# A change to a kernel

A Trainium2 kernel in raw Bass. Each change is traced through the code before it is run; then its result is given, and at the end why.

## The inputs

From the reference program:

~~~python
D_MODEL = 1024
BATCH = 1
SEQ = 1024
DEPTH = 1
DEC_BATCH = 1
DEC_SEQ = 32
PAST_LEN = 1024
CHUNK = 64
N_HEADS = 16
N_KV_HEADS = 4
HEAD_DIM = 64
GROUP = N_HEADS // N_KV_HEADS
WINDOW = 128
N_BACK_CHUNKS = WINDOW // CHUNK
D_ATTN = N_HEADS * HEAD_DIM
D_KV = N_KV_HEADS * HEAD_DIM
D_LRU = D_MODEL
N_LRU_BLOCKS = 16
LRU_BLOCK = D_LRU // N_LRU_BLOCKS
LRU_C = 8.0
LRU_CONV_W = 4
D_FF = 3 * D_MODEL
FFN_CONV_W = 3
N_BRANCH = 2
D_IN = 2 * D_LRU + D_ATTN + 2 * D_KV + N_BRANCH * D_MODEL
IN_SPLITS = [D_LRU, 2 * D_LRU, 2 * D_LRU + D_ATTN, 2 * D_LRU + D_ATTN + D_KV, 2 * D_LRU + D_ATTN + 2 * D_KV]
EPS = 1e-6
NEG = -1e30
kernel_name = "hawk_swa_sink_convffn_stream"
~~~

The reference program's inputs, by name, type and shape:

~~~text
x_prompt: float32 [1, 1024, 1024]
x_sample: float32 [1, 32, 1024]
state_lru_conv: float32 [1, 1, 3, 1024]
state_lru_h: float32 [1, 1, 1024]
cache_k: float32 [1, 1, 128, 4, 64]
cache_v: float32 [1, 1, 128, 4, 64]
state_ffn_conv: float32 [1, 1, 2, 3072]
g_mix: float32 [1, 1024]
w_in: float32 [1, 1024, 5632]
b_gate: float32 [1, 2048]
w_lru_conv: float32 [1, 4, 1024]
b_lru_conv: float32 [1, 1024]
w_lru_a: float32 [1, 16, 64, 64]
b_lru_a: float32 [1, 1024]
w_lru_i: float32 [1, 16, 64, 64]
b_lru_i: float32 [1, 1024]
lru_lambda: float32 [1, 1024]
g_q: float32 [1, 64]
g_k: float32 [1, 64]
attn_sink: float32 [1, 16]
w_br_lru: float32 [1, 1024, 1024]
w_br_attn: float32 [1, 1024, 1024]
w_out: float32 [1, 1024, 1024]
g_ffn: float32 [1, 1024]
w_up: float32 [1, 1024, 6144]
w_ffn_conv: float32 [1, 3, 3072]
b_ffn_conv: float32 [1, 3072]
w_down: float32 [1, 3072, 1024]
~~~

## The kernel

This version passes the check below. Parts that the changes do not touch are left out, as marked.

~~~python
from contextlib import ExitStack
import concourse.bass as bass
import numpy as np
from concourse import mybir
F32 = mybir.dt.float32
F32R = mybir.dt.float32r
ACT = mybir.ActivationFunctionType
ALU = mybir.AluOpType
AXX = mybir.AxisListType.X
P = 128
DM, SEQ, DSEQ, PAD = 1024, 1024, 32, 4
NKV, HD, CHUNK, WIN = 4, 64, 64, 128
DFF = 3 * DM
KT = DM // P
# ... lines 15 to 17 left out
CHUNKS = [(0, 354), (354, 354), (708, 352)]
# ... lines 19 to 28 left out
PAIR_F = PAIR_O + KT // 2
FFN_PARTS = FT // KT
PAIRS_PER_PART = KT + KT // 2
NPAIR = PAIR_F + FFN_PARTS * PAIRS_PER_PART
NSLOT = 2 * NPAIR
def out_before(p):
    return 3 * (p if p <= PAIR_V else p - 1)
# ... lines 36 to 59 left out
class Count:
    def __init__(self, sem):
        self.sem, self.n, self.turns = sem, 0, []
    def inc(self, ins):
        ins.then_inc(self.sem, 1)
# ... lines 65 to 76 left out
def build(nc, xT, W, wab, vecs, mats, kc, vc, yT, o_lconv, o_h, o_fconv, o_kp, o_ks, o_vp, o_vs):
    ctx = ExitStack()
    with ctx:
        def sem(name):
            return ctx.enter_context(nc.semaphore(name))
        base = [(nc.sbuf_base + 63) // 64 * 64]
        end = nc.sbuf_usable_end
        def place(name, shape, dt, at=None):
            size = 4 * int(np.prod(shape[1:]))
            if at is None:
                at = base[0]
# ... lines 88 to 90 left out
        def sb(name, shape, dt=F32, at=None):
            return place(name, shape, dt, at)[0]
        FULL = [P, KT, T]
        x_hi, _ = place("x_hi", FULL, F32R)
        x_lo, _ = place("x_lo", FULL, F32R)
# ... lines 96 to 98 left out
        resid = sb("resid", FULL, F32, at_c)
        sqsum = sb("sqsum", FULL, F32, at_d)
        h_hi = sb("h_hi", FULL, F32R, at_d)
        h_lo = sb("h_lo", FULL, F32R, at_e)
        act_hi, act_lo = x_hi, x_lo
# ... lines 104 to 110 left out
        pt = sb("pt", [P, 2, 4 * P], F32, at_e + 6 * T * 4)
        kout = sb("kout", [P, 2, WIN + DSEQ], F32, at_e + (5 * T * 4 + 31) // 32 * 32)
        w_raw, w_hi, w_lo = [], [], []
        for s in range(2):
            r, at = place(f"w_raw{s}", [P, DM], F32)
            w_raw.append(r)
            w_lo.append(sb(f"w_lo{s}", [P, DM], F32R, at))
            w_hi.append(sb(f"w_hi{s}", [P, DM], F32R))
        vec = sb("vec", [P, NVEC])
        mat = sb("mat", [P, 3, P])
        ident, ones, bones = mat[:, 0, :], mat[:, 1, :], mat[:, 2, :]
        halfb = sb("halfb", [P, 4 * KT])
        lamc = sb("lamc", [P, 2, KT])
        lam_t = sb("lam_t", [P, 5, KT])
        st_lconv = sb("st_lconv", [P, KT, 2, LRU_HIST])
        st_h = sb("st_h", [P, KT, 2])
        st_fconv = sb("st_fconv", [P, FT, 2, FFN_HIST])
        negsink = sb("negsink", [P, 12])
        epsc = sb("epsc", [P, 2])
        warm = sb("warm", [P, 1])
        tr = base[0]
        gates_bytes = 3 * 1440
        GG = [sb(f"GG{i}", [P, 354], F32, tr + 1440 * i) for i in range(3)]
        U = sb("U", [P, LRU_HIST + T], F32, tr)
        base[0] += gates_bytes
        FA = sb("FA", [P, T])
        FI = sb("FI", [P, T])
        FS = sb("FS", [P, T])
        XC = [sb(f"XC{i}", [P, 354]) for i in range(3)]
        wabs = sb("wabs", [P, 2, P])
        at = [tr]
        def ta(name, shape):
            size = 4 * int(np.prod(shape[1:]))
            t = sb(name, shape, F32, at[0])
            at[0] += (size + 31) // 32 * 32
            assert at[0] <= end
# ... lines 147 to 150 left out
        prS = ta("prS", [P, 2, 2 * P])
        kcs = ta("kcs", [P, 2, WIN])
        vcs = ta("vcs", [P, 2 * P])
        rq = ta("rq", [P, 2, 2, 2 * NC + 2])
        nrq = ta("nrq", [P, 2, 2, 2 * NC + 2])
        small = [ta(f"small{i}", [P, 6, 4]) for i in range(2)]
        at = [tr]
        GB = ta("GB", [P, FFN_HIST + T])
        GC = [ta(f"GC{i}", [P, 354]) for i in range(3)]
        GV = [ta(f"GV{i}", [P, 354]) for i in range(3)]
        at = [tr]
# ... lines 162 to 170 stand in the diff
        def V(name, i=0, n=1):
            a, _ = VEC[name]
            return vec[:, a + i:a + i + n]
        def VD(name, i, n=1):
            a, _ = VEC[name]
            return vec[:, bass.ds(i + a, n)]
        def row(t, k, c0, cn):
            if isinstance(k, int):
                return t[:, k, c0:c0 + cn]
            return t[:, bass.ds(k, 1), c0:c0 + cn].rearrange("p a n -> p (a n)")
# ... lines 181 to 187 stand in the diff
        s_cache = sem("cache_loaded")
        s_xres = [sem(f"residual_x_loaded{k}") for k in range(2)]
        s_wab = sem("lru_gate_weights_loaded")
        wx_loaded, wy_loaded = sem("wx_loaded"), sem("wy_loaded")
        wx_ready, wy_ready = sem("wx_ready"), sem("wy_ready")
        w_hi_done = sem("w_hi_done")
        x_done, y_done = sem("x_done"), sem("y_done")
        x_act, y_act = sem("x_freed_by_act"), sem("y_freed_by_act")
        x_dve, y_dve = sem("x_freed_by_dve"), sem("y_freed_by_dve")
        act_c, dve_c = sem("act_chain"), sem("dve_chain")
        s_eps, s_exp_lam, s_lamc = sem("eps_set"), sem("exp_lambda"), sem("lambda_ready")
        n_sq, n_acc, n_ps, n_rt, n_dg, n_bc, n_f32, n_hi, n_lo = (
            sem(f"norm_{x}") for x in ("squares", "summed", "psum", "root", "diagonals", "broadcast", "f32", "hi", "lo"))
        n_rbc = sem("norm_factor_copied")
        m2_hi, m2_lo = sem("sum_of_branches_hi"), sem("sum_of_branches_lo")
        f_act = sem("ffn_gated")
        h_ps, h_rt, h_rdy = (sem(f"heads_norm_{x}") for x in ("psum", "root", "ready"))
        a_sink = sem("att_sink_less_top")
        v_done, v_free = sem("v_done"), sem("v_freed")
        a_kc, a_qs, a_qrt, a_S, a_stat, a_exp, a_nrm, a_T, a_ev, a_O, a_hi, a_lo = (
            sem(f"att_{x}") for x in ("cached_k_scaled", "q_sums", "q_roots", "scores", "stats", "exp", "normalised", "transposed",
                                      "p_copied", "out", "hi", "lo"))
        r_fix, r_x0, r_xc, r_ps, r_tanh, r_in, r_sqa, r_om, r_root, r_h, r_z, r_hi, r_lo = (
            sem(f"lru_{x}") for x in ("history", "x0", "xc", "psum", "tanh", "inputs", "a_squared", "one_minus_a2", "root", "h",
                                      "z", "hi", "lo"))
        m_mrg, m_hi, m_lo = sem("merged"), sem("merged_hi"), sem("merged_lo")
        f_fix, f_c0, f_conv, f_gelu, f_hi, f_lo = (
            sem(f"ffn_{x}") for x in ("history", "c0", "conv", "gelu", "hi", "lo"))
        s_out = sem("outputs_stored")
        s_own = [sem(f"own_{x}") for x in ("pool", "pe", "act")]
# ... lines 218 to 242 left out
        SUMS_BANK, SUMS_COL = (6, 3), (0, 2 * P)
# ... lines 244 to 252 left out
        def fill_of(g):
            if g < Q1_BLOCKS:
                p0, first, n = PAIR_Q1, sum(Q1_STEPS[:g]), Q1_STEPS[g]
            elif g < BLOCKS - 1:
# ... lines 257 to 261 left out
            for i in range(first, first + n):
                c = chunk_of(p0, i // KT)
                if not work or work[-1][0] != c:
                    work.append((c, []))
                work[-1][1].append(i % KT)
            return work
        def filled_in(g):
            return [c for c, ks in fill_of(g) if ks[-1] == KT - 1]
        LAST_CHUNKS = [chunk_of(PAIR_G, c) for c in range(3 * G_TILES + 1, 3 * KT)]
        @block.sync
        def _(sp):
            sp.dma_start(vec[:, :], vecs).then_inc(s_vec, 16)
            sp.dma_start(w_raw[0][:, :], W[0]).then_inc(wx_loaded, 16)
            for n, (c0, cn) in enumerate(CHUNKS):
                for h in range(2):
                    kk = slice(h * KT // 2, (h + 1) * KT // 2)
                    sp.dma_start(resid[:, kk, c0:c0 + cn], xT[kk, :, c0:c0 + cn].rearrange("k p n -> p k n")).then_inc(s_x[2 * n + h], 16)
# ... lines 279 to 285 stand in the diff
            sp.wait_ge(r_lo, START + 3 * KT)
            sp.dma_start(o_lconv, st_lconv[:, :, :, :]).then_inc(s_out, 16)
            sp.dma_start(o_h, st_h[:, :, :]).then_inc(s_out, 16)
            sp.wait_ge(f_lo, 3 * FT)
            sp.dma_start(o_fconv, st_fconv[:, :, :, :]).then_inc(s_out, 16)
            for k in range(KT):
                sp.wait_ge(x_dve if k % 2 == 0 else y_dve, (X_END if k % 2 == 0 else Y_END) - 3 * (KT // 2 - 1 - k // 2))
                sp.dma_start(yT[k], resid[:, k, :]).then_inc(s_out, 16)
# ... lines 294 to 303 stand in the diff
                    pool.wait_ge(w_hi_done, p * 2 + (s + 1))
                    nc.gpsimd.tensor_tensor(w_lo[s][:, :], w_raw[s][:, :], w_hi[s][:, :].bitcast(F32), ALU.subtract).then_inc(ready, 1)
# ... lines 306 to 323 stand in the diff
            def tile(s, i, p0, hi, lo, free=None, freed=None, before=None, after=None):
                pe.wait_ge(wx_ready if s == 0 else wy_ready, i + (p0 + 1))
                for n, (c0, cn) in enumerate(CHUNKS):
                    if free is not None:
                        pe.wait_ge(free, freed + (n - 2))
                    chunk(s, n, hi, lo, None if before is None else lambda k: before(n, k))
                    if after is not None:
                        after(n)
            def loop_tiles(p0, trips, hix, lox, hiy, loy, fx, x0, fy, y0):
                with pe.Fori(0, trips) as i:
                    tile(0, i, p0, hix, lox, fx, i * 3 + x0)
                    tile(1, i, p0, hiy, loy, fy, i * 3 + y0)
            def last_row(sem_, value):
                def before(n, k):
                    if k == KT - 1:
                        pe.wait_ge(sem_, value + (n + 1))
                return before
            def norm_sums(n):
                pe.wait_ge(n_acc, START + n + 1)
                if n:
                    pe.wait_ge(n_dg, n)
                for b, (_, off) in enumerate(NORM_BLOCKS[3 * n:3 * n + 3]):
                    c0, at = CHUNKS[n][0] + off, 6 * n + 2 * b
                    last = nc.tensor.matmul(bank[6][:, at:at + 2], nacc[:, c0:c0 + P], ones[:, 0:2], start=True, stop=True)
                last.then_inc(n_ps, 1)
            def norm_spread(n):
                pe.wait_ge(n_dg, n + 1)
                if n:
                    pe.wait_ge(n_rbc, n)
                for b, (_, off) in enumerate(NORM_BLOCKS[3 * n:3 * n + 3]):
                    last = nc.tensor.matmul(bank[7][:, off:off + P], ones, dg[:, 3 * n + b, :], start=True, stop=True)
                last.then_inc(n_bc, 1)
            def unscaled(s, n, beside=None):
                def before(k):
                    if s == 0:
                        pe.wait_ge(x_rlo, KT * n + k + 1)
                    if beside is not None:
                        beside(k)
                chunk(s, n, x_hi, x_lo, before)
            pe.wait_ge(s_zero, 1)
# ... lines 364 to 372 left out
            def v_half(tt, s):
                t0 = tt * P if tt < SEQ // P else T - P
                to = bank[tt % 6]
                for k in range(4 * s, 4 * s + 4):
                    for j, (w, x) in enumerate(((w_hi, x_hi), (w_hi, x_lo), (w_lo, x_hi))):
                        last = nc.tensor.matmul(to[:, 0:2 * P], x[:, k, t0:t0 + P], w[s][:, (k % 4) * 2 * P:(k % 4 + 1) * 2 * P],
                                                start=(k == 0 and j == 0), stop=(k == KT - 1 and j == 2))
                return last
            def query_sums(a, b):
                for u in range(units_of(b)):
                    t0 = SMP if b == NC else b * CHUNK + u * DSEQ
                    sq = q_sq[a][:, t0:t0 + DSEQ, :].rearrange("p t r -> p (t r)")
                    at = SUMS_COL[a] + 2 * (2 * b + u)
                    last = nc.tensor.matmul(bank[SUMS_BANK[a]][:, at:at + 2], sq, bones[:, 0:P:HD], start=True, stop=True)
                if b == NC:
                    last.then_inc(a_qs, 1)
            def scores(g):
# ... lines 390 to 396 left out
                lo = max(0, b - 2) * CHUNK
                for u in range(units_of(b)):
                    for e in range(2):
                        rows = slice(64 * e, 64 * e + 64)
                        q = queries(q_rows[a], e, b, u)
                        if b == NC:
                            nc.tensor.matmul(bank[4 + e][:, 0:DSEQ], q, kG[a][rows, SMP:T], start=True, stop=True)
                            last = nc.tensor.matmul(bank[4 + e][:, DSEQ:DSEQ + WIN], q, kcs[rows, a, :], start=True, stop=True)
                        else:
                            n = keys_of(b)[1]
                            last = nc.tensor.matmul(bank[4 + e][:, u * 192:u * 192 + n], q, kG[a][rows, lo:lo + n], start=True, stop=True)
                last.then_inc(a_S, 1)
            def transposes(g):
# ... lines 410 to 413 left out
                for i, (c0, kn, _) in enumerate(groups_of(b)):
                    for v in range(2 * units_of(b)):
                        last = nc.tensor.transpose(bank[6 + i][0:kn, v * P:v * P + P], pr_of(b)[:, v, c0:c0 + kn], ident)
                last.then_inc(a_T, 1)
            def product(g):
# ... lines 419 to 424 left out
                for e in range(2):
                    ch = slice(a * P + 64 * e, a * P + 64 * e + 64)
                    for i, (_, kn, m) in enumerate(groups):
                        v = vcs[0:kn, ch] if m is None else vtok[0:kn, m, ch]
                        last = nc.tensor.matmul(bank[3][64 * e:64 * e + 64, 0:n], v, pt[0:kn, i, e * n:e * n + n],
                                                start=(i == 0), stop=(i == len(groups) - 1))
                last.then_inc(a_O, 1)
            def beside(s, p, n, ks):
                if ks[0] == 0:
                    if n == 0:
                        pe.wait_ge(wx_ready if s == 0 else wy_ready, p + 1)
                    if s == 1:
                        pe.wait_ge(x_act, out_before(p) + n + 1)
                    elif p == PAIR_Q1:
                        pe.wait_ge(v_free, 7 + n)
                    else:
                        pe.wait_ge(y_act, out_before(p) + n - 2)
                chunk(s, n, x_hi, x_lo, to=n, ks=ks)
            def fill(work):
                for (s, p, n), ks in work:
                    beside(s, p, n, ks)
            pe.wait_ge(wx_ready, 1)
            unscaled(0, 0)
            pe.wait_ge(wy_ready, 1)
            unscaled(1, 0)
            unscaled(0, 1)
            unscaled(0, 2)
# ... lines 452 to 463 stand in the diff
                    key_sum(0, 1)
                elif (n, k) == (1, 0):
                    key_sum(0, 2)
# ... lines 467 to 477 stand in the diff
            for tt in range(6):
                pe.wait_ge(*((x_act, out_before(2) + tt + 1) if tt < 3 else (y_act, out_before(2) + tt - 2)))
                v_half(tt, 0)
            pe.wait_ge(wy_ready, PAIR_V + 1)
            for tt in range(3):
                v_half(tt, 1).then_inc(v_done, 1)
            pe.wait_ge(h_rt, 6)
            for tt in range(6, 9):
                pe.wait_ge(v_free, tt - 5)
                v_half(tt, 0).then_inc(x_done, 1)
                if tt == 6:
# ... lines 489 to 493 left out
            v_half(6, 1).then_inc(y_done, 1)
            pe.wait_ge(v_free, 6)
            scores(0)
            for tt in range(7, 9):
                v_half(tt, 1).then_inc(y_done, 1)
            (s, p, n), ks = fill_of(0)[0]
            beside(s, p, n, ks[:6])
            scores(1)
            transposes(0)
            beside(s, p, n, ks[6:])
            fill(fill_of(0)[1:])
            for g in range(1, BLOCKS):
# ... lines 506 to 509 left out
                if g in SUMS_AT:
                    pe.wait_ge(x_act, out_before(PAIR_G))
                    pe.wait_ge(y_act, out_before(PAIR_G))
# ... lines 513 to 522 left out
            tile(0, 0, PAIR_B, c_hi, d_lo, y_act, out_before(PAIR_B))
            tile(1, 0, PAIR_B, c_hi, d_lo)
            loop_tiles(PAIR_B + 1, KT // 2 - 1, c_hi, d_lo, c_hi, d_lo, x_dve, X_DVE["B"] + 3, y_dve, Y_DVE["B"] + 3)
            def gated(p0, stage, between=None, second=None, before=None):
                xa, ya, xd = X_ACT[stage], Y_ACT[stage], X_DVE[stage]
                tile(0, 0, p0, x_hi, x_lo, x_act, xa)
                if between is not None:
                    between()
                tile(1, 0, p0, x_hi, x_lo, y_act, ya, before=second)
                pe.wait_ge(x_act, xa + 3)
                if before is not None:
                    pe.wait_ge(r_lo, START + 3 * (KT - 1))
                tile(0, 0, p0 + 1, c_hi, d_lo, before=before)
                tile(1, 0, p0 + 1, x_hi, x_lo, y_act, ya + 3)
                with pe.Fori(0, KT - 3) as i:
                    tile(0, i, p0 + 2, c_hi, d_lo, x_dve, i * 3 + (xd + 3))
                    tile(1, i, p0 + 2, x_hi, x_lo, y_act, i * 3 + (ya + 6))
                tile(0, 0, p0 + KT - 1, c_hi, d_lo, x_dve, xd + 3 * (KT - 2))
                tile(1, 0, p0 + KT - 1, c_hi, d_lo, y_act, ya + 3 * (KT - 1))
# ... lines 542 to 547 left out
            tile(0, 0, PAIR_R, x_hi, x_lo, x_dve, X_DVE["G0"])
# ... lines 549 to 565 left out
            def second_norm(n, k):
                if k == KT - 1:
                    pe.wait_ge(m2_lo, 3 * (KT - 1) + n + 1)
                if (n, k) == (0, KT - 1):
                    pe.wait_ge(n_acc, START + 3 + 3 * KT)
                    for m, (c0, _) in enumerate(CHUNKS):
                        for b, (_, off) in enumerate(NORM_BLOCKS[3 * m:3 * m + 3]):
                            at = 2 * (3 * m + b)
                            last = nc.tensor.matmul(bank[6][:, at:at + 2], nacc[:, c0 + off:c0 + off + P], ones[:, 0:2], start=True, stop=True)
                    last.then_inc(n_ps, 1)
                elif n == 2 and k in (0, KT // 2):
                    second_spread(k // (KT // 2))
            def second_spread(m):
# ... lines 579 to 581 left out
                for b, (_, off) in enumerate(NORM_BLOCKS[3 * m:3 * m + 3]):
                    last = nc.tensor.matmul(bank[7 - m % 2][:, off:off + P], ones, dg[:, 3 * m + b, :], start=True, stop=True)
                last.then_inc(n_bc, 1)
            def up(f, j, before=None, second=None):
                pair = f * PAIRS_PER_PART + j
                tile(0, pair, PAIR_F, h_hi, h_lo, x_dve, f * (UP + DOWN) + j * 3 + X_DVE["F"], before=before)
                tile(1, pair, PAIR_F, h_hi, h_lo, y_dve, f * (UP + DOWN) + j * 3 + Y_DVE["F"], before=second)
            def down(f):
                pe.wait_ge(f_lo, f * (3 * KT) + 3 * (KT - 1))
                pe.sem_inc(s_own[1], 1)
                with pe.Fori(0, KT // 2) as j:
                    pair = f * PAIRS_PER_PART + j
                    tile(0, pair, PAIR_F + KT, act_hi, act_lo, x_dve, f * (UP + DOWN) + j * 3 + (X_DVE["F"] + UP),
                         before=last_row(f_lo, f * (3 * KT) + 3 * (KT - 1)))
# ... lines 596 to 598 left out
            with pe.Fori(0, KT - 1) as j:
                up(0, j + 1)
            down(0)
            with pe.Fori(0, FFN_PARTS - 1) as i:
                f = i + 1
                with pe.Fori(0, KT) as j:
# ... lines 605 to 607 left out
        def _(act):
            A = nc.scalar.activation
            def wait(sem_, value):
                act.wait_ge(sem_, value)
                act.sem_inc(s_own[2], 1)
            def norm_root(n):
                act.wait_ge(n_ps, n + 1)
                A(nst[:, 0, 6 * n:6 * n + 6], bank[6][:, 6 * n:6 * n + 6], ACT.Sqrt, bias=epsc[:, 0:1], scale=1.0 / DM).then_inc(n_rt, 1)
            def norm_copy(n):
                c0, cn = CHUNKS[n]
                act.wait_ge(n_bc, n + 1)
                A(rbc[:, c0:c0 + cn], bank[7][:, 0:cn], ACT.Copy).then_inc(n_rbc, 1)
            def unscaled_hi(n, h):
                c0, cn = CHUNKS[n]
                act.wait_ge(s_x[2 * n + h], 16)
                for k in range(4 * h, 4 * h + 4):
                    A(x_hi[:, k, c0:c0 + cn], resid[:, k, c0:c0 + cn], ACT.Copy, scale=V("g_mix", k)).then_inc(x_rhi, 1)
            def scaled_hi(n):
                c0, cn = CHUNKS[n]
                act.wait_ge(y_done, 3 + n + 1)
                for k in range(KT):
                    act.wait_ge(n_f32, KT * n + k + 1)
                    A(x_hi[:, k, c0:c0 + cn], resid[:, k, c0:c0 + cn], ACT.Copy).then_inc(n_hi, 1)
# ... lines 631 to 635 left out
            act.sem_inc(r_tanh, START)
            act.wait_ge(s_eps, 1)
            A(warm[:, :], epsc[:, 0:1], ACT.Sqrt)
            act.wait_ge(wx_loaded, 16)
            A(w_hi[0][:, :], w_raw[0][:, :], ACT.Copy).then_inc(s_w0, 1)
# ... lines 641 to 644 left out
            def head_copy(s, p, n):
                c0, cn = CHUNKS[n]
                act.wait_ge(x_done if s == 0 else y_done, 3 * p + n + 1)
                A((kG[s] if p == 0 else q_rows[0][:, :, s])[:, c0:c0 + cn], bank[3 * s + n][:, 0:cn], ACT.Copy).then_inc(x_act if s == 0 else y_act, 1)
            for n in (1, 2):
                for h in range(2):
                    unscaled_hi(n, h)
            head_copy(0, 0, 0)
            head_copy(1, 0, 0)
            squares(1)
            head_copy(0, 0, 1)
            norm_root(0)
            squares(2)
# ... lines 658 to 678 stand in the diff
                c0, cn = CHUNKS[n]
                act.wait_ge(x_done if s == 0 else y_done, 3 * p + n + 1)
                A(to[:, c0:c0 + cn], bank[b][:, 0:cn], ACT.Copy)
                A(square[:, c0:c0 + cn], bank[b][:, 0:cn], ACT.Square).then_inc(x_act if s == 0 else y_act, 1)
            def key_root(a, c):
                c0, cn = CHUNKS[c]
                m = 3 * a + c
                act.wait_ge(h_ps, m + 1)
                if m > 2:
                    act.wait_ge(h_rdy, m - 2)
                A(irms[:, c0:c0 + cn], bank[6 + m % 2][:, 0:cn], ACT.Sqrt, bias=epsc[:, 0:1], scale=1.0 / HD).then_inc(h_rt, 1)
            def v_out(tt):
                act.wait_ge(*((v_done, tt + 1) if tt < 6 else (y_done, 3 * PAIR_V + tt - 5)))
                A(vtok[:, tt, :], bank[tt % 6][:, 0:2 * P], ACT.Copy).then_inc(v_free, 1)
# ... lines 693 to 696 left out
            def exps(g):
                a, b = block_of(g)
                act.wait_ge(a_stat, g + 1)
                sm, (at, keys), nu = small[g % 2], keys_of(b), 2 * units_of(b)
                for v in range(nu):
                    e, u = (v // 2, v % 2) if nu == 4 else (v, 0)
                    A(pr_of(b)[:, v, at:at + keys], bank[4 + e][:, u * 192:u * 192 + keys], ACT.Exp,
# ... lines 704 to 706 left out
            def att_hi(g):
# ... lines 708 to 710 left out
                A(c_hi[:, 4 * a:4 * a + 4, columns(b)], bank[3][:, 0:4 * cn].rearrange("p (t r) -> p r t", r=4),
                  ACT.Copy).then_inc(a_hi, 1)
            def gate_out(s, p, n):
                c0, cn = CHUNKS[n]
                j = GATES[2 * (p - PAIR_G) + s]
                act.wait_ge(x_done if s == 0 else y_done, 3 * p + n + 1)
                A(merged[:, j, c0:c0 + cn], bank[n][:, 0:cn], ACT.Tanh, bias=halfb[:, KT + j:KT + j + 1],
                  scale=0.5).then_inc(x_act if s == 0 else y_act, 1)
            def head_squares(p, s_):
                for n, (c0, cn) in enumerate(CHUNKS):
                    to, square = (kG[s_], k_sq[s_]) if p == 0 else (q_rows[0][:, :, s_], q_sq[0][:, :, s_])
                    act.wait_ge(h_scl, 6 * p + 3 * s_ + n + 1)
                    A(square[:, c0:c0 + cn], to[:, c0:c0 + cn], ACT.Square).then_inc(h_sqd, 1)
            def last_queries(s_):
                for n in range(3):
                    head_out(s_, 2, n, q_rows[0][:, :, 2 + s_], q_sq[0][:, :, 2 + s_], 3 * s_ + n)
# ... lines 727 to 780 left out
            def first_gate(p0, half0):
                for n, (c0, cn) in enumerate(CHUNKS):
                    act.wait_ge(x_done, 3 * p0 + n + 1)
                    A(GG[n][:, 0:cn], bank[n][:, 0:cn], ACT.Tanh, bias=halfb[:, half0:half0 + 1], scale=0.5).then_inc(x_act, 1)
            def gates(p0, half0, stage):
                def gate(i, n):
                    cn = CHUNKS[n][1]
                    wait(y_done, i * 3 + (3 * p0 + n + 1))
                    wait(x_dve, i * 3 + (X_DVE[stage] + n + 1))
                    A(GG[n][:, 0:cn], bank[3 + n][:, 0:cn], ACT.Tanh, bias=halfb[:, cols(i + (half0 + 1), 1)],
                      scale=0.5).then_inc(y_act, 1)
                def merged_hi(k):
                    act.wait_ge(m_mrg, 3 * k + 3)
                    A(row(x_hi, k, 0, T), row(merged, k, 0, T), ACT.Copy, scale=0.5).then_inc(m_hi, 1)
# ... lines 795 to 797 left out
                act.wait_ge(y_done, 3 * (p0 + KT - 1))
# ... lines 799 to 806 left out
            def lru_u(j, n):
                c0, cn = CHUNKS[n]
                wait(x_done, j * 3 + (3 * PAIR_R + n + 1))
                A(U[:, LRU_HIST + c0:LRU_HIST + c0 + cn], bank[n][:, 0:cn], ACT.Copy).then_inc(x_act, 1)
# ... lines 811 to 828 left out
            def lru_gelu(j):
                for n, (c0, cn) in enumerate(CHUNKS):
                    wait(y_done, j * 3 + (3 * PAIR_R + n + 1))
                    A(row(sqsum, j, c0, cn), bank[3 + n][:, 0:cn], ACT.Gelu_apprx_tanh).then_inc(y_act, 1)
            def lru_hi(j):
                for n, (c0, cn) in enumerate(CHUNKS):
                    wait(r_z, j * 3 + (n + 1))
                    A(row(c_hi, j, c0, cn), FA[:, c0:c0 + cn], ACT.Copy).then_inc(r_hi, 1)
# ... lines 837 to 872 left out
            for n, (c0, cn) in enumerate(CHUNKS):
                act.wait_ge(m_mrg, 3 * (KT - 1) + n + 1)
                A(row(x_hi, KT - 1, c0, cn), row(merged, KT - 1, c0, cn), ACT.Copy, scale=0.5).then_inc(m_hi, 1)
            act.wait_ge(y_done, 3 * PAIR_O)
# ... lines 877 to 880 left out
            def h_parts(i, s, n):
                (c0, cn), free, freed = CHUNKS[n], (x_dve, y_dve)[s], (X_DVE, Y_DVE)[s]["O"]
                wait(free, i * 3 + (freed + n + 1))
                A(row(h_hi, i * 2 + s, c0, cn), row(resid, i * 2 + s, c0, cn), ACT.Copy, scale=VD("g_ffn", i * 2 + s)).then_inc(m2_hi, 1)
                wait(n_acc, i * 6 + (START + 3 + 3 * s + n - 5))
                A(ntmp[3 * s + n][:, 0:cn], row(resid, i * 2 + s, c0, cn), ACT.Square).then_inc(n_sq, 1)
            with act.Fori(0, KT // 2) as i:
# ... lines 888 to 891 left out
            A(nst[:, 0, :], bank[6][:, 0:2 * len(NORM_BLOCKS)], ACT.Sqrt, bias=epsc[:, 0:1], scale=1.0 / DM).then_inc(n_rt, 1)
            for n, (c0, cn) in enumerate(CHUNKS):
                act.wait_ge(n_bc, 3 + n + 1)
                A(rbc[:, c0:c0 + cn], bank[7 - n % 2][:, 0:cn], ACT.Copy).then_inc(n_rbc, 1)
            with act.Fori(0, FFN_PARTS) as f:
                with act.Fori(0, KT) as j:
# ... lines 898 to 906 left out
                    for n, (c0, cn) in enumerate(CHUNKS):
                        wait(f_act, ft * 3 + (3 + n + 1))
                        A(row(act_hi, j, c0, cn), GV[n][:, 0:cn], ACT.Copy).then_inc(f_hi, 1)
        @block.vector
        def _(dve):
# ... lines 912 to 916 left out
            def norm_scale(n):
# ... lines 918 to 920 left out
                D.tensor_scalar(m, bank[6][:, 6 * n:6 * n + 6], -0.5 / DM, -0.5 * EPS, ALU.mult, ALU.add)
                link(D.tensor_tensor(t, y, y, ALU.mult))
                link(D.tensor_tensor(t, t, m, ALU.mult))
                link(D.scalar_tensor_tensor(y, t, 1.5, y, ALU.add, ALU.mult))
                for b in range(3):
                    last = D.tensor_scalar(dg[:, 3 * n + b, :], ident, y[:, 2 * b:2 * b + 1], None, ALU.mult)
                last.then_inc(n_dg, 1)
            def unscaled_lo(n, ks=range(KT)):
                c0, cn = CHUNKS[n]
                for k in ks:
                    dve.wait_ge(x_rhi, KT * n + k + 1)
                    D.scalar_tensor_tensor(x_lo[:, k, c0:c0 + cn], resid[:, k, c0:c0 + cn], V("g_mix", k),
                                           x_hi[:, k, c0:c0 + cn].bitcast(F32), ALU.mult, ALU.subtract).then_inc(x_rlo, 1)
            def norm_rows(n):
                c0, cn = CHUNKS[n]
                dve.wait_ge(n_rbc, n + 1)
                for k in range(KT):
                    D.scalar_tensor_tensor(resid[:, k, c0:c0 + cn], resid[:, k, c0:c0 + cn], V("g_mix", k),
                                           rbc[:, c0:c0 + cn], ALU.mult, ALU.mult).then_inc(n_f32, 1)
            def scaled_lo(n):
                c0, cn = CHUNKS[n]
                for k in range(KT):
                    dve.wait_ge(n_hi, KT * n + k + 1)
                    D.tensor_tensor(x_lo[:, k, c0:c0 + cn], resid[:, k, c0:c0 + cn],
                                    x_hi[:, k, c0:c0 + cn].bitcast(F32), ALU.subtract).then_inc(n_lo, 1)
            def head_scale(p, s_):
                for n, (c0, cn) in enumerate(CHUNKS):
# ... lines 948 to 953 stand in the diff
            dve.sem_inc(f_act, 3)
            dve.sem_inc(r_lo, START)
            D.memset(epsc[:, 0:1], EPS)
            D.memset(epsc[:, 1:2], HD * EPS).then_inc(s_eps, 1)
            dve.wait_ge(s_w0, 1)
            D.tensor_tensor(w_lo[0][:, :], w_raw[0][:, :], w_hi[0][:, :].bitcast(F32), ALU.subtract).then_inc(wx_ready, 1)
            def x_sums(n, h):
                c0, cn = CHUNKS[n]
                ck, r = slice(c0, c0 + cn), h * KT // 2
                dve.wait_ge(n_sq, 2 * n + h + 1)
                link(D.tensor_tensor(sqsum[:, r:r + 2, ck], sqsum[:, r:r + 2, ck], sqsum[:, r + 2:r + 4, ck], ALU.add))
                link(D.tensor_tensor(sqsum[:, r, ck], sqsum[:, r, ck], sqsum[:, r + 1, ck], ALU.add))
                if h:
                    D.tensor_tensor(nacc[:, ck], sqsum[:, 0, ck], sqsum[:, KT // 2, ck], ALU.add).then_inc(n_acc, 1)
# ... lines 968 to 970 left out
            unscaled_lo(1)
            x_sums(0, 1)
            unscaled_lo(2)
            dve.wait_ge(s_mat, 16)
            norm_scale(0)
            x_sums(1, 0)
            x_sums(1, 1)
            norm_rows(0)
            norm_scale(1)
            x_sums(2, 0)
# ... lines 981 to 990 stand in the diff
            link(D.tensor_scalar(negsink[:, :], V("sink_p", 0, 12), -1.0, None, ALU.mult))
            def key_norm(a, c):
                c0, cn = CHUNKS[c]
                ck = slice(c0, c0 + cn)
                dve.wait_ge(h_rt, 3 * a + c + 1)
                link(D.reciprocal(irms[:, ck], irms[:, ck]))
                link(D.scalar_tensor_tensor(kG[a][:, ck], kG[a][:, ck], V("g_k"), irms[:, ck], ALU.mult, ALU.mult))
                if c == 2:
                    D.tensor_copy(kout[:, a, 0:WIN], kG[a][:, SEQ - WIN:SEQ])
                    link(D.tensor_copy(kout[:, a, WIN:WIN + DSEQ], kG[a][:, SMP:T]))
# ... lines 1001 to 1007 left out
            def stats(g):
# ... lines 1009 to 1022 left out
                D.tensor_tensor(sm[:, 2, 0:nu], sm[:, 1, 0:nu], negsink[:, sink0:sink0 + nu], ALU.subtract).then_inc(a_sink, 1)
            def normalise(g):
                b = block_of(g)[1]
                sm, (at, keys), nu = small[g % 2], keys_of(b), 2 * units_of(b)
                dve.wait_ge(a_exp, g + 1)
                link(D.tensor_tensor(sm[:, 5, 0:nu], sm[:, 4, 0:nu], sm[:, 3, 0:nu], ALU.add))
                link(D.reciprocal(sm[:, 5, 0:nu], sm[:, 5, 0:nu]))
                for v in range(nu):
                    last = D.tensor_scalar(pr_of(b)[:, v, at:at + keys], pr_of(b)[:, v, at:at + keys], sm[:, 5, v:v + 1], None, ALU.mult)
                last.then_inc(a_nrm, 1)
            def p_out(g):
# ... lines 1034 to 1038 left out
                else:
                    for i, (_, kn, _) in enumerate(groups):
                        last = D.tensor_copy(pt[0:kn, i, 0:n], bank[6 + i][0:kn, 0:n])
                    last.then_inc(a_ev, 1)
            def att_lo(g):
# ... lines 1044 to 1047 left out
                D.tensor_tensor(d_lo[here], bank[3][:, 0:4 * cn].rearrange("p (t r) -> p r t", r=4), c_hi[here].bitcast(F32),
                                ALU.subtract).then_inc(a_lo, 1)
# ... lines 1050 to 1072 left out
            e, s_, s2, ac = (lam_t[:, i, :] for i in (1, 2, 3, 4))
# ... lines 1074 to 1086 left out
            dve.wait_ge(x_act, out_before(PAIR_B))
            dve.wait_ge(y_act, out_before(PAIR_B))
            with dve.Fori(0, KT // 2) as i:
                for s, (done, free) in enumerate(((x_done, x_dve), (y_done, y_dve))):
                    for n, (c0, cn) in enumerate(CHUNKS):
                        dve.wait_ge(done, i * 3 + (3 * PAIR_B + n + 1))
                        D.scalar_tensor_tensor(row(merged, i * 2 + s, c0, cn), row(merged, i * 2 + s, c0, cn), 1.0,
                                               bank[3 * s + n][:, 0:cn], ALU.add, ALU.mult).then_inc(free, 1)
            dve.wait_ge(s_out, 16 * 6)
            def joins(p0, stage, join, then):
                ya = Y_ACT[stage]
                def one(j, n):
                    dve.wait_ge(y_act, j * 3 + (ya + n - 2))
                    dve.wait_ge(x_done, j * 3 + (3 * p0 + 3 + n + 1))
                    join(j, n, XB, x_dve)
                dve.wait_ge(x_act, X_ACT[stage] + 3)
# ... lines 1103 to 1110 left out
            def last_join(p0, stage, join, then):
                for n in range(3):
                    dve.wait_ge(y_act, Y_ACT[stage] + 3 * (KT - 2) + n + 1)
                    dve.wait_ge(y_done, 3 * (p0 + KT - 1) + n + 1)
# ... lines 1115 to 1118 left out
            def lru_history(j):
                dve.wait_ge(x_act, j * 3 + (X_ACT["R"] + 3))
# ... lines 1121 to 1132 left out
            def lru_inputs(j, n):
# ... lines 1134 to 1136 left out
                D.scalar_tensor_tensor(FI[:, ck], FI[:, ck], 1.0, XC[n][:, 0:cn], ALU.add, ALU.mult).then_inc(r_in, 1)
                dve.wait_ge(r_sqa, j * 3 + (n + 1))
                D.scalar_tensor_tensor(FS[:, ck], FS[:, ck], 1.0, row(resid, j, c0, cn), ALU.add, ALU.mult).then_inc(r_om, 1)
            def lru_scan(j):
# ... lines 1141 to 1144 left out
                D.tensor_tensor_scan(FI[:, SMP:T], FA[:, SMP:T], FI[:, SMP:T], VD("h0", j), ALU.mult, ALU.add).then_inc(r_h, 1)
# ... lines 1146 to 1148 left out
                for n, (c0, cn) in enumerate(CHUNKS):
                    dve.wait_ge(y_act, j * 3 + (Y_ACT["R"] + n + 1))
                    D.tensor_tensor(FA[:, c0:c0 + cn], FI[:, c0:c0 + cn], row(sqsum, j, c0, cn), ALU.mult).then_inc(r_z, 1)
            def lru_lo(j):
                for n, (c0, cn) in enumerate(CHUNKS):
                    dve.wait_ge(r_hi, j * 3 + (n + 1))
                    D.tensor_tensor(row(d_lo, j, c0, cn), FA[:, c0:c0 + cn], row(c_hi, j, c0, cn).bitcast(F32),
                                    ALU.subtract).then_inc(r_lo, 1)
# ... lines 1157 to 1174 left out
            def join_lru(j, n, banks, freed):
                c0, cn = CHUNKS[n]
                D.scalar_tensor_tensor(GV[n][:, 0:cn], GG[n][:, 0:cn], 1.0, banks[n][:, 0:cn], ALU.add, ALU.mult).then_inc(freed, 1)
                dve.wait_ge(freed, Y_DVE["G0"] + n + 1 if freed is y_dve else j * 3 + (X_DVE["G0"] + n + 1))
                D.tensor_tensor(row(merged, j, c0, cn), row(merged, j, c0, cn), GV[n][:, 0:cn], ALU.add).then_inc(m_mrg, 1)
            def merged_lo(k):
                dve.wait_ge(m_hi, k + 1)
                D.scalar_tensor_tensor(row(x_lo, k, 0, T), row(merged, k, 0, T), 0.5, row(x_hi, k, 0, T).bitcast(F32),
                                       ALU.mult, ALU.subtract).then_inc(m_lo, 1)
            def last_merged_lo(n):
                c0, cn = CHUNKS[n]
                dve.wait_ge(m_hi, KT + n)
                D.scalar_tensor_tensor(row(x_lo, KT - 1, c0, cn), row(merged, KT - 1, c0, cn), 0.5,
                                       row(x_hi, KT - 1, c0, cn).bitcast(F32), ALU.mult, ALU.subtract).then_inc(m_lo, 1)
# ... lines 1189 to 1193 left out
            def h_out(i, s, n):
                (c0, cn), done, free = CHUNKS[n], (x_done, y_done)[s], (x_dve, y_dve)[s]
                dve.wait_ge(done, i * 3 + (3 * PAIR_O + n + 1))
                D.tensor_tensor(row(resid, i * 2 + s, c0, cn), bank[3 * s + n][:, 0:cn], row(sqsum, i * 2 + s, c0, cn),
                                ALU.add).then_inc(free, 1)
                dve.wait_ge(m2_hi, i * 6 + (3 * s + n + 1))
                D.scalar_tensor_tensor(row(h_lo, i * 2 + s, c0, cn), row(resid, i * 2 + s, c0, cn), VD("g_ffn", i * 2 + s),
                                       row(h_hi, i * 2 + s, c0, cn).bitcast(F32), ALU.mult, ALU.subtract).then_inc(m2_lo, 1)
                dve.wait_ge(n_sq, i * 6 + (6 + 3 * s + n + 1))
                dve.wait_ge(n_acc, i * 6 + (START + 3 + 3 * s + n - 2))
                D.tensor_tensor(nacc[:, c0:c0 + cn], nacc[:, c0:c0 + cn], ntmp[3 * s + n][:, 0:cn], ALU.add).then_inc(n_acc, 1)
# ... lines 1205 to 1215 left out
            for b in range(len(NORM_BLOCKS)):
                last = D.tensor_scalar(dg[:, b, :], ident, y[:, 2 * b:2 * b + 1], None, ALU.mult)
                if b % 3 == 2:
                    last.then_inc(n_dg, 1)
            dve.wait_ge(n_rbc, 3 + 3)
            link(D.memset(GB[:, 0:FFN_HIST], 0.0))
            with dve.Fori(0, FFN_PARTS) as f:
                ch.enter(f, 4 * KT)
                with dve.Fori(0, KT) as j:
# ... lines 1225 to 1227 left out
                    for n, (c0, cn) in enumerate(CHUNKS):
                        dve.wait_ge(x_done, p3 + (3 * PAIR_F + n + 1))
# ... lines 1230 to 1267 left out
def kernel(**inputs):
# ... lines 1269 to 1284 left out
    slots = []
# ... lines 1286 to 1297 left out
    W = np.stack(slots)
# ... lines 1299 to 1326 left out
    for name, a in (("xT", xT.reshape(KT, P, T)), ("W", W), ("wab", wab), ("vecs", vecs), ("mats", mats), ("kc", kc), ("vc", vc)):
        arrays[name] = ct(a)
        args.append(nc.dram_tensor(name, list(a.shape), F32, kind="ExternalInput").ap())
    outs = dict(yT=[KT, P, T], lconv=[P, KT, 2, LRU_HIST], h=[P, KT, 2], fconv=[P, FT, 2, FFN_HIST],
                kp=[2, P, WIN], ks=[2, P, DSEQ], vp=[WIN, 2 * P], vs=[DSEQ, 2 * P])
    for name, shape in outs.items():
        args.append(nc.dram_tensor("o_" + name, shape, F32, kind="ExternalOutput").ap())
# ... lines 1334 to 1341 left out
    def last(r_):
# ... lines 1343 to 1346 left out
~~~

## The check

Each version is built for the chip and then run in the instruction-level simulator with its race detector on. The run must end, and the outputs must be finite and agree with the reference within bounds. A version can fail by a data race, a semaphore race, a deadlock, NaN or inf, wrong values, a read of memory that it has not written, or a refusal by the build. The simulator fills memory that was never written with NaN and refuses most reads of bytes that still belong to an earlier tile.

## Change 1, to the kernel above

~~~diff
--- before.py
+++ after.py
@@ -162,9 +162,13 @@
         nacc = ta("nacc", [P, T])
         nst = ta("nst", [P, 4, 2 * len(NORM_BLOCKS)])
         dg = ta("dg", [P, len(NORM_BLOCKS), P])
+        at_n = at[0]
         ntmp = [ta(f"ntmp{i}", [P, 354]) for i in range(6)]
         rbc = ta("rbc", [P, T])
         zeros = ntmp[0]
+        early = sb("w_early", [P, DM], F32, at_n)
+        w_lo.append(sb("w_early_lo", [P, DM], F32R, at_n))
+        w_hi.append(sb("w_early_hi", [P, DM], F32R, at_n + 4 * DM))
         bankpair = [ctx.enter_context(nc.psum_tensor(f"banks{b}", [P, 2, 512], F32)) for b in range(4)]
         bank = [bankpair[b // 2][:, b % 2, :] for b in range(8)]
         XB, YB = bank[0:3], bank[3:6]
@@ -181,7 +185,8 @@
         def cols(c0, n):
             return slice(c0, c0 + n) if isinstance(c0, int) else bass.ds(c0, n)
         s_vec, s_mat = sem("tables_loaded"), sem("matrices_loaded")
-        s_zero, s_w0 = sem("zeros_set"), sem("first_weights_hi")
+        s_zero, s_w0, s_w5 = sem("zeros_set"), sem("first_weights_hi"), sem("sixth_weights_hi")
+        s_early, s_ehi, e_ready = sem("early_weights_loaded"), sem("early_weights_hi"), sem("early_weights_ready")
         x_rhi, x_rlo = sem("x_hi_unscaled"), sem("x_lo_unscaled")
         h_scl, h_sqd = sem("heads_scaled"), sem("heads_squared")
         s_x = [sem(f"x_loaded{i}") for i in range(2 * len(CHUNKS))]
@@ -279,7 +284,15 @@
                     if (n, h) == (0, 0):
                         sp.dma_start(w_raw[1][:, :], W[1]).then_inc(wy_loaded, 16)
             sp.dma_start(mat[:, :, :], mats).then_inc(s_mat, 16)
-            with sp.Fori(0, NPAIR - 1) as i:
+            sp.wait_ge(x_done, 1)
+            sp.dma_start(early[:, :], W[4]).then_inc(s_early, 16)
+            sp.wait_ge(x_done, 3)
+            sp.dma_start(w_raw[0][:, :], W[2]).then_inc(wx_loaded, 16)
+            sp.wait_ge(y_done, 3)
+            sp.dma_start(w_raw[1][:, :], W[3]).then_inc(wy_loaded, 16)
+            sp.wait_ge(y_done, 6)
+            sp.dma_start(w_raw[1][:, :], W[5]).then_inc(wy_loaded, 16)
+            with sp.Fori(2, NPAIR - 1) as i:
                 for s, (done, loaded) in enumerate(((x_done, wx_loaded), (y_done, wy_loaded))):
                     sp.wait_ge(done, i * 3 + 3)
                     sp.dma_start(w_raw[s][:, :], W[bass.ds(i * 2 + (2 + s), 1)].rearrange("a p n -> (a p) n")).then_inc(loaded, 16)
@@ -294,10 +307,10 @@
             sp.wait_ge(s_out, 16 * (6 + 3 + KT))
         @block.gpsimd
         def _(pool):
-            def split(p, slots=(0, 1)):
+            def split(p, slots=(0, 1), fewer=0):
                 for s in slots:
                     loaded, ready = ((wx_loaded, wx_ready), (wy_loaded, wy_ready))[s]
-                    pool.wait_ge(loaded, p * 16 + 16)
+                    pool.wait_ge(loaded, p * 16 + (16 if s else 16 - fewer))
                     if not isinstance(p, int):
                         pool.sem_inc(s_own[0], 1)
                     nc.gpsimd.tensor_scalar(w_hi[s][:, :], w_raw[s][:, :], 1.0, 0.0, ALU.mult, ALU.add).then_inc(w_hi_done, 1)
@@ -306,18 +319,28 @@
             nc.gpsimd.memset(zeros[:, :], 0.0).then_inc(s_zero, 1)
             pool.sem_inc(w_hi_done, 1)
             split(0, (1,))
-            with pool.Fori(0, NPAIR - 1) as i:
-                split(i + 1)
+            pool.wait_ge(s_early, 16)
+            pool.wait_ge(x_rlo, 3 * KT)
+            nc.gpsimd.tensor_scalar(w_hi[2][:, :], early[:, :], 1.0, 0.0, ALU.mult, ALU.add).then_inc(s_ehi, 1)
+            pool.wait_ge(s_ehi, 1)
+            nc.gpsimd.tensor_tensor(w_lo[2][:, :], early[:, :], w_hi[2][:, :].bitcast(F32), ALU.subtract).then_inc(e_ready, 1)
+            split(1)
+            pool.sem_inc(wx_ready, 1)
+            pool.sem_inc(w_hi_done, 2)
+            pool.wait_ge(s_w5, 1)
+            nc.gpsimd.tensor_tensor(w_lo[1][:, :], w_raw[1][:, :], w_hi[1][:, :].bitcast(F32), ALU.subtract).then_inc(wy_ready, 1)
+            with pool.Fori(2, NPAIR - 1) as i:
+                split(i + 1, fewer=16)
         @block.tensor
         def _(pe):
-            def chunk(s, n, hi, lo, before=None, to=None, ks=range(KT)):
+            def chunk(s, n, hi, lo, before=None, to=None, ks=range(KT), wt=None):
                 cc, cn = CHUNKS[n]
                 out = bank[3 * s + n if to is None else to]
                 for k in ks:
                     if before is not None:
                         before(k)
                     for j, (w, x) in enumerate(((w_hi, hi), (w_hi, lo), (w_lo, hi))):
-                        last = nc.tensor.matmul(out[:, 0:cn], w[s][:, k * P:(k + 1) * P], x[:, k, cc:cc + cn],
+                        last = nc.tensor.matmul(out[:, 0:cn], w[s if wt is None else wt][:, k * P:(k + 1) * P], x[:, k, cc:cc + cn],
                                                 start=(k == 0 and j == 0), stop=(k == KT - 1 and j == 2))
                 if ks[-1] == KT - 1:
                     last.then_inc(x_done if s == 0 else y_done, 1)
@@ -452,12 +475,18 @@
             pe.wait_ge(s_mat, 16)
             norm_sums(0)
             unscaled(1, 1, lambda k: k == 6 and norm_spread(0))
-            unscaled(1, 2, lambda k: k == 6 and norm_sums(1))
-            def scales_between(n, k):
-                if (n, k) == (1, 4):
-                    norm_spread(1)
-                elif (n, k) == (2, 4):
-                    norm_sums(2)
+            unscaled(1, 2)
+            def scales_between(t):
+                def before(n, k):
+                    if (t, n, k) == (0, 0, 4):
+                        norm_sums(1)
+                    elif (t, n, k) == (0, 2, 0):
+                        norm_spread(1)
+                    elif (t, n, k) == (1, 0, 2):
+                        norm_sums(2)
+                    elif (t, n, k) == (1, 1, 2):
+                        norm_spread(2)
+                return before
             def keys_between(n, k):
                 if (n, k) == (0, 4):
                     key_sum(0, 0)
@@ -467,11 +496,12 @@
                     key_sum(1, 0)
                 elif (n, k) == (2, 0):
                     key_sum(1, 1)
-            def scaled(n, k):
-                pe.wait_ge(n_lo, KT * n + k + 1)
-            tile(0, 0, 1, x_hi, x_lo, x_act, out_before(1), before=scales_between)
-            tile(1, 0, 1, x_hi, x_lo, y_act, out_before(1), before=lambda n, k: (n, k) == (1, 4) and norm_spread(2))
-            tile(0, 0, 2, x_hi, x_lo, x_act, out_before(2), before=scaled)
+            tile(0, 0, 1, x_hi, x_lo, x_act, out_before(1), before=scales_between(0))
+            tile(1, 0, 1, x_hi, x_lo, y_act, out_before(1), before=scales_between(1))
+            pe.wait_ge(e_ready, 1)
+            for n in range(3):
+                pe.wait_ge(x_act, out_before(2) + n - 2)
+                chunk(0, n, x_hi, x_lo, lambda k: pe.wait_ge(n_lo, KT * n + k + 1), wt=2)
             tile(1, 0, 2, x_hi, x_lo, y_act, out_before(2), before=keys_between)
             key_sum(1, 2)
             pe.wait_ge(wx_ready, PAIR_V + 1)
@@ -658,21 +688,23 @@
             head_copy(0, 0, 2)
             norm_copy(0)
             head_copy(1, 0, 1)
+            head_copy(1, 0, 2)
             norm_root(1)
-            head_copy(1, 0, 2)
             norm_copy(1)
             act.wait_ge(n_acc, START + 3)
             head_copy(0, 1, 0)
             head_copy(0, 1, 1)
             norm_root(2)
             head_copy(0, 1, 2)
+            norm_copy(2)
             scaled_hi(0)
             head_copy(1, 1, 0)
-            norm_copy(2)
             scaled_hi(1)
             head_copy(1, 1, 1)
             scaled_hi(2)
             head_copy(1, 1, 2)
+            act.wait_ge(wy_loaded, 3 * 16)
+            A(w_hi[1][:, :], w_raw[1][:, :], ACT.Copy).then_inc(s_w5, 1)
             A(halfb[:, 0:2 * KT], V("bg_lru", 0, 2 * KT), ACT.Copy, scale=0.5)
             A(halfb[:, 2 * KT:4 * KT], V("b_a", 0, 2 * KT), ACT.Copy, scale=0.5)
             def head_out(s, p, n, to, square, b):
@@ -948,6 +980,7 @@
                     to = kG[s_] if p == 0 else q_rows[0][:, :, s_]
                     dve.wait_ge(x_act if s_ == 0 else y_act, 3 * p + n + 1)
                     D.tensor_tensor(to[:, c0:c0 + cn], to[:, c0:c0 + cn], rbc[:, c0:c0 + cn], ALU.mult).then_inc(h_scl, 1)
+                    dve.wait_ge(h_scl, 6 * p + 3 * s_ + n + 1)
             dve.sem_inc(x_dve, 3)
             dve.sem_inc(y_dve, 3)
             dve.sem_inc(n_acc, START)
@@ -981,10 +1014,11 @@
             x_sums(2, 1)
             norm_rows(1)
             norm_scale(2)
+            norm_rows(2)
             scaled_lo(0)
-            norm_rows(2)
             scaled_lo(1)
             scaled_lo(2)
+            dve.wait_ge(n_lo, 3 * KT)
             for p in range(2):
                 for s_ in range(2):
                     head_scale(p, s_)
~~~

### Trace

1. The diff, hunk by hunk.
- Buffers: `early`/`w_lo[2]` at `at_n` and `w_hi[2]` at `at_n + 4*DM`, on top of `ntmp`.
- Semaphores: adds `s_w5`, `s_early`, `s_ehi`, `e_ready`.
- Sync: loads W[4] early and W[2], W[3], W[5] by hand; the loop starts at 2.
- Pool: splits `early`, does `split(1)`, bumps `wx_ready` and `w_hi_done`, does the lo of W[5]; loop from 2 with `fewer=16`.
- PE: `chunk` gains `wt`; norm sums and spreads move (banks 6, 7); pair 2 slot 0 uses `wt=2`.
- ACT: reorders norm copies; adds `w_hi[1]` from W[5].
- DVE: extra waits on `h_scl` and `n_lo`; `norm_rows(2)` moves ahead of `scaled_lo(0)`.

2. Space. `ntmp` is six tiles of 354*4 = 1416 bytes, rounded to 1440, 8640 in all. The new tiles take 4096 + 4096 = 8192 from `at_n`. They end before `rbc`, at `at_n + 8640`, and `dg` lies below `at_n`. No growth.

3. Does the W[4] DMA overwrite `zeros` (`ntmp[0]`) while it is in use? Pool's memset signals `s_zero`, PE waits for it, and the DMA waits for `x_done` 1, raised by the last matmul of `unscaled(0, 0)`. The Trainium skill's TensorE page says matmuls complete in program order, so earlier warm-up reads are finished. The printed `ntmp` users, in `h_parts` and `h_out`, come with pair O. Attention tiles also overlay this range. Those PE-fed, such as `vtok`, come after the `x_done` 9 matmuls in PE order. The cache load into `kcs`/`vcs` stands in left-out lines and cannot be placed.

4. Load counts on slot 0. `wx_loaded`: W[0] 16, W[2] 32, then loop trip i=2 loads W[6], giving 48. Pool's `split(3, fewer=16)` waits 3*16 + 0 = 48. A middle trip i=10 loads W[22] and raises it to 16*11 = 176; `split(11)` waits 176. The last, i=NPAIR-2, loads W[2*NPAIR-2]; the load is the (NPAIR-1)th, and the wait is 16*(NPAIR-1). Equal.

5. Slot 1. `wy_loaded`: W[1] 16, W[3] 32, W[5] 48, W[7] 64. `split(3)` waits 3*16+16 = 64. ACT waits 48, reachable only after W[5], issued after `y_done` 6. That requires W[3] consumed, so two loads never share the count in flight.

6. Overwrites of `w_raw`/`w_lo`, which share bytes. W[2] waits `x_done` 3, W[3] waits `y_done` 3, W[5] waits `y_done` 6, W[6] waits `x_done` 9, W[7] waits `y_done` 9. Pair 1 slot 0 ended at `x_done` 6, so W[6] is late but safe.

7. `w_hi_done`: `sem_inc` 1, `split(0,(1,))` makes 2 and waits 2. `split(1)` makes 3 and 4, waiting 3 and 4. The bump of 2 makes 6. `split(3)` makes 7 and waits 3*2+1 = 7, then 8. The count holds.

8. `wx_ready`: DVE 1, `split(1)` 2, bump 3, `split(3)` 4. PE waits 2 for pair 1, `e_ready` for pair 2, and `PAIR_V + 1` next. Can the sequencer's bump land before the `w_lo[0]` subtract finishes, letting the wait for 2 through early? Before the bump the sequencer waits `w_hi_done` 4, raised by the slot 1 `tensor_scalar`, queued behind that subtract. The PSUM page of the Trainium skill calls the GpSimd queue strict FIFO, but the GPSIMD page warns that cores run ahead of each other. Completion there still requires every core, and each core reaches the later instruction only after its share of the subtract. All shares are therefore done. Closed.

9. `wy_ready`: 1, 2, then 3 from Pool's subtract of W[5] after `s_w5`. `tile(1, 0, 2)` waits 0 + 3. ACT's write of `w_hi[1]` follows `wy_loaded` 48, after `y_done` 6, so PE no longer reads the old contents. Pool's earlier write is ordered through `wy_ready` and PE.

10. Early split. Pool waits `s_early` 16 and `x_rlo` 24; the latter comes from DVE `unscaled_lo(2)`, fed by ACT without need of pair 1 weights. `w_hi[2]` is written, `s_ehi` 1, then `w_lo[2]` over `early` as an elementwise subtract in place, `e_ready` 1. All readers in `chunk(..., wt=2)` follow `e_ready`. The lambda with `n` is called inside its own trip, so it waits 1..8, 9..16, 17..24.

11. Deadlock over the norm steps, in PE order.
- t=0 chunk 0 needs `wx_ready` 2, `x_act` 1; `norm_sums(1)` needs `n_acc` START+2 and `n_dg` 1. DVE reaches x_sums(1,1) after `n_rt` 1. Met.
- chunk 2: `norm_spread(1)` needs `n_dg` 2. DVE needs `n_rbc` 1 from the first spread and `n_rt` 2 from ACT, whose preceding `head_copy(1,0,2)` needs only `y_done` 3. Met.
- t=1 chunk 0: `norm_sums(2)` needs START+3, which DVE gives before `norm_rows(1)`. Met.
- t=1 chunk 1: `norm_spread(2)` needs `n_dg` 3; DVE has `n_rbc` 2, and ACT's `norm_root(2)` needs `x_done` 5 and `n_ps` 3. Met.

12. ACT after that: `norm_copy(2)` needs `n_bc` 3, given in t=1 chunk 1, whose own `y_act` 2 and next 3 come from pair 0 copies already passed. `scaled_hi(0)` needs `y_done` 4, `n_f32` 8. `scaled_hi(2)` needs `n_f32` 24; DVE runs `norm_rows(2)` before any `scaled_lo`, which removes a cycle with `n_hi`. No circular wait.

13. Banks 6 and 7. `norm_sums(2)` waits `n_dg` 2, after both ACT's and DVE's reads of bank 6. `norm_spread(n)` waits `n_rbc` n. `key_sum(0, 0)` follows pair 2 slot 0's `n_lo` 24, behind `norm_scale(2)` and, through `n_rbc` 3, the copy from bank 7. Bank accesses are ordered.

14. DVE reads. `scaled_lo` reads `resid` after `n_hi`, which ACT raises only after `n_f32`; that covers the same-engine read after write. PE's old `x_lo` reads are over by `y_done` 3+n+1. The new `h_scl` waits equal the increment just made: 1 for (0,0,0), 12 for (1,1,2). `n_lo` 24 is reached.

15. `chunk(0, n, ...)` still raises `x_done` 7..9, and its bank waits are `x_act` 4..6, from `head_copy(0, 1, n)`. Formats: FP32 to F32R by ACT and Pool mirrors the first slot's ops, all in SBUF.

16. Weighing. No count misses and no cycle appears. The riskiest new access is the W[4] DMA over `ntmp[0]`, closed by `sp.wait_ge(x_done, 1)`. The remaining doubt is the unseen cache load, which might fall in the same bytes before `x_done` 9. The forecast is a pass.

Verdict before the run: it passes the check (chance of passing: 80 in 100).

### Result

The version passed the check. It also gave the right result on a Trainium2 chip.

## Why change 1 passed

A near version failed with a semaphore race:

~~~text
SemaphoreRace: SP (I-137) increments semaphore 122:wx_loaded from 32 to 48 and is not ordered after Pool (I-205)'s wait for it >= 32, which can be met by SP (I-134) (incremented it to 32) and also by this update: on hardware the wait may pass after either.
~~~

From that version to this one:

~~~diff
--- before.py
+++ after.py
@@ -291,5 +291,4 @@
             sp.wait_ge(y_done, 3)
             sp.dma_start(w_raw[1][:, :], W[3]).then_inc(wy_loaded, 16)
-            sp.sem_inc(wx_loaded, 16)
             sp.wait_ge(y_done, 6)
             sp.dma_start(w_raw[1][:, :], W[5]).then_inc(wy_loaded, 16)
@@ -309,8 +308,8 @@
         @block.gpsimd
         def _(pool):
-            def split(p, slots=(0, 1)):
+            def split(p, slots=(0, 1), fewer=0):
                 for s in slots:
                     loaded, ready = ((wx_loaded, wx_ready), (wy_loaded, wy_ready))[s]
-                    pool.wait_ge(loaded, p * 16 + 16)
+                    pool.wait_ge(loaded, p * 16 + (16 if s else 16 - fewer))
                     if not isinstance(p, int):
                         pool.sem_inc(s_own[0], 1)
@@ -332,5 +331,5 @@
             nc.gpsimd.tensor_tensor(w_lo[1][:, :], w_raw[1][:, :], w_hi[1][:, :].bitcast(F32), ALU.subtract).then_inc(wy_ready, 1)
             with pool.Fori(2, NPAIR - 1) as i:
-                split(i + 1)
+                split(i + 1, fewer=16)
         @block.tensor
         def _(pe):
~~~

Slot 0 loads W[4] into `early` on its own semaphore `s_early`. `wx_loaded` therefore counts one load fewer than the pair number suggests, and something must make up 16.

The near version did so with `sp.sem_inc(wx_loaded, 16)`, issued by SP after the W[2] and W[3] loads had been started. SP had waited for `y_done` 3, but nothing there made it wait for W[2] to land or for Pool's `split(1)` wait. With W[0] counted, the semaphore stands at 16. Pool's wait for 32 can then be met by W[2]'s completion or by the bare increment, and in the second case Pool would split bytes that have not arrived. The message says this: I-137 raises 32 to 48, I-134 raised it to 32, and the wait may pass after either. I-137 is the `sem_inc`: in the order of SP's code it is the third raise of `wx_loaded`, after W[0] (16) and W[2] (32), and it is the increment that was removed.

This version deletes the increment and lowers the target instead: `16 if s else 16 - fewer`, with `split(i + 1, fewer=16)`. Only landed loads raise `wx_loaded`: W[0] 16, W[2] 32, W[6] 48, and `split(3)` waits for 48. W[6] waits for `x_done` 9, which follows pair 1 and so Pool's wait for 32.

The rule comes from the message; the DMA page of the Trainium skill describes the same hazard for two DMAs that share a semaphore.

The trace in hindsight. Step 4 decided it: slot 0's count rises by loads alone and meets `fewer=16` at 48, 176 and 16*(NPAIR-1), all of which recount. It did not spell out that W[6] cannot land before Pool's wait for 32, though step 6 gives the `x_done` 9 wait that orders it. Step 5 closes the same risk for slot 1. One clause of step 12 is false: moving `norm_rows(2)` ahead of `scaled_lo(0)` removes no cycle. `scaled_lo(0)` needs `n_hi` 8, which needs only `n_f32` 8 from `norm_rows(0)`, and ACT's `norm_copy(2)` stands before `scaled_hi(0)`, so the old DVE order would not have deadlocked either. The step's conclusion, no circular wait, holds.

Step 3 rested on left-out lines for the place of `vtok` and for the cache load into `kcs`/`vcs`. Steps 11 and 13 relied on the unprinted waits at the head of `norm_scale`. The result settles the cache-load doubt for the checker; the chip run gave the right result but does not prove order on every schedule.

To carry over. When a load moves to its own semaphore and leaves a gap in a shared count, check whether the gap is made up by a bare increment issued while another load on that semaphore is in flight and a wait on it is pending, or by a lower wait target.
